# A change to a kernel

A Trainium2 kernel in raw Bass. Each change is traced through the code before it is run; then its result is given, and at the end why.

## The inputs

From the reference program:

~~~python
D_MODEL = 1024
BATCH = 1
SEQ = 1024
DEPTH = 2
DEC_BATCH = 8
DEC_SEQ = 16
PAST_LEN = 1024
CHUNK = 64
Q_BLOCK = 128
N_EVEN = (DEPTH + 1) // 2
N_ODD = DEPTH // 2
DN_ALPHA = (2.0 * DEPTH) ** 0.25
DN_BETA = (8.0 * DEPTH) ** -0.25
LN_EPS = 1e-5
NORM_EPS = 1e-6
ROPE_THETA = 500000.0
MLA_HEADS = 8
MLA_Q_LORA = 256
MLA_KV_LORA = 256
MLA_NOPE = 64
MLA_ROPE = 32
MLA_V = 64
MLA_SCALE = (MLA_NOPE + MLA_ROPE) ** -0.5
RET_HEADS = 8
RET_DK = 64
RET_DV = 64
RET_THETA = 10000.0
GLA_HEADS = 4
GLA_DK = 64
GLA_DV = 128
GLA_LOW_RANK = 16
GLA_GATE_NORM = 16.0
SWA_HEADS = 8
SWA_KV_HEADS = 2
SWA_GROUP = SWA_HEADS // SWA_KV_HEADS
SWA_HD = 64
WINDOW = 128
WINDOW_CHUNKS = WINDOW // CHUNK
SWA_ROT = SWA_HD // 4
SWA_SCALE = SWA_HD ** -0.5
D_FF = 2816
CONV_W = 3
EVEN_SIZES = (MLA_Q_LORA, MLA_KV_LORA, MLA_ROPE, RET_HEADS * RET_DK, RET_HEADS * RET_DK, RET_HEADS * RET_DV, RET_HEADS * RET_DV)
IN_EVEN = sum(EVEN_SIZES)
IN_ODD = sum(ODD_SIZES)
~~~

The reference program's inputs, by name, type and shape:

~~~text
x_prompt: float32 [1, 1024, 1024]
x_sample: float32 [8, 16, 1024]
cache_mla_ckv: float32 [1, 8, 1024, 256]
cache_mla_kpe: float32 [1, 8, 1024, 32]
state_ret: float32 [1, 8, 8, 64, 64]
state_gla: float32 [1, 8, 4, 64, 128]
cache_swa_k: float32 [1, 8, 128, 2, 64]
cache_swa_v: float32 [1, 8, 128, 2, 64]
state_ffn_conv: float32 [2, 8, 2, 5632]
w_in_even: float32 [1, 1024, 2592]
mla_q_norm: float32 [1, 256]
mla_w_uq: float32 [1, 256, 768]
mla_kv_norm: float32 [1, 256]
mla_w_ukv: float32 [1, 256, 1024]
ret_norm: float32 [1, 512]
w_out_even: float32 [1, 1024, 1024]
w_in_odd: float32 [1, 1024, 2320]
gla_w_a2: float32 [1, 16, 256]
gla_b_a: float32 [1, 256]
gla_norm: float32 [1, 512]
swa_sinks: float32 [1, 8]
w_out_odd: float32 [1, 1024, 1024]
ffn_w_up: float32 [2, 1024, 5632]
ffn_conv_w: float32 [2, 3, 5632]
ffn_conv_b: float32 [2, 5632]
ffn_w_down: float32 [2, 2816, 1024]
ln_mix_g: float32 [2, 1024]
ln_mix_b: float32 [2, 1024]
ln_ffn_g: float32 [2, 1024]
ln_ffn_b: float32 [2, 1024]
~~~

## The kernel

This version passes the check below. Parts that the changes do not touch are left out, as marked.

~~~python
from contextlib import contextmanager
import numpy as np
import concourse.bass as bass
from concourse import mybir
F = mybir.dt.float32
R = mybir.dt.float32r
ACT = mybir.ActivationFunctionType
ALU = mybir.AluOpType
AX = mybir.AxisListType
P = 128
D = 1024
KD = D // P
SEQ = 1024
TP = SEQ // P
NT = TP + 1
TOK = NT * P
NB = 8
ST = 16
# ... lines 19 to 21 left out
NORM_EPS = 1e-6
# ... lines 23 to 25 left out
HD = 64
FF = 2816
NJ = FF // P
GRP = 384
# ... lines 30 to 33 left out
        self.eng, self.sem, self.done, self.n, self.i, self.per = eng, sem, 0, 0, None, 0
# ... lines 35 to 39 left out
    def loop(self, count, per):
        self.done, self.n, self.per = self.done + self.n, 0, per
        with self.eng.Fori(0, count) as i:
            self.i = i
            yield i
        assert self.n == per, (str(self.sem), "links in a turn:", self.n)
        self.done, self.n, self.i = self.done + count * per, 0, None
class Ctx:
    def __init__(self, nc, A):
        self.nc, self.A = nc, A
    def sb(self, name, shape, dt=F):
        return self.nc.alloc_sbuf_tensor(name, shape, dt)
    def sem(self, name):
        return self.nc.alloc_semaphore(name=name)
def one(ap, i):
    return ap[bass.ds(i, 1)].squeeze(0)
class Split:
    def __init__(self, c, name, n, width, src, ring=4):
        self.c, self.n, self.width, self.src, self.ring = c, n, width, src, ring
        self.raw = c.sb(name + "_raw", [P, ring, width])
        self.hi = c.sb(name + "_hi", [P, n, width], R)
        self.lo = c.sb(name + "_lo", [P, n, width], R)
        self.ld = [c.sem(f"{name}_loaded{s}") for s in range(ring)]
        self.w_hi = c.sem(name + "_hi_done")
        self.w_split = [c.sem(f"{name}_split_{e}") for e in ("pool", "dve")]
    def load(self, sp, i=0):
        for k in range(self.n):
            sp.wait_ge(self.w_split[k % 2], i * (self.n // 2) + k // 2 + 1)
            sp.dma_start(self.raw[:, k % self.ring, :], self.src(i, k)).then_inc(self.ld[k % self.ring], 16)
    def make_hi(self, act, i=0, ks=None):
        for k in ks or range(self.n):
            act.wait_ge(self.ld[k % self.ring], i * (self.n // self.ring) * 16 + (k // self.ring + 1) * 16)
            self.c.nc.scalar.activation(self.hi[:, k, :], self.raw[:, k % self.ring, :], ACT.Copy).then_inc(self.w_hi, 1)
    def free_slots(self, pool):
        for split in self.w_split:
            pool.sem_inc(split, self.ring // 2)
    def make_lo(self, eng, ops, half, i=0):
        for k in range(half, self.n, 2):
            eng.wait_ge(self.w_hi, i * self.n + k + 1)
            ops.tensor_tensor(self.lo[:, k, :], self.raw[:, k % self.ring, :],
                              self.hi[:, k, :].bitcast(F), ALU.subtract).then_inc(self.w_split[half], 1)
    def wait(self, pe, k, i=0):
        pe.wait_ge(self.w_split[k % 2], i * (self.n // 2) + k // 2 + 1 + self.ring // 2)
def mm3(nc, out, a, b, first, last):
    nc.tensor.matmul(out, a[0], b[0], start=first, stop=False)
    nc.tensor.matmul(out, a[0], b[1], start=False, stop=False)
    return nc.tensor.matmul(out, a[1], b[0], start=False, stop=last)
def project_tile(c, pe, w, t, out, cols, i=0):
    for k in range(KD):
        if t == 0:
            w.wait(pe, k, i)
        xs = slice(t * P, (t + 1) * P)
        last = mm3(c.nc, out, (c.xTh[:, k, xs], c.xTl[:, k, xs]), (w.hi[:, k, cols], w.lo[:, k, cols]),
                   k == 0, k == KD - 1)
    return last
def phase_start(c):
    nc, A = c.nc, c.A
    ld, hi, ms = c.sem("start_loaded"), c.sem("start_hi"), c.sem("start_done")
    raw = c.XM
# ... lines 99 to 121 left out
    nc, A, PS = c.nc, c.A, c.PS
# ... lines 123 to 126 left out
    nrm = c.sb("lat_norm", [P, 512])
    tmp = c.sb("kpe_tmp", [P, GRP])
    prj, ev, tr, tev, kp = (c.sem("lat_" + s) for s in ("projected", "evacuated", "transposed", "latT_ready", "kpe_projected"))
    rs_in, rs_out, nd, ld, outs, dch, ach = (c.sem("lat_" + s) for s in
                                       ("squares", "rstd", "normed", "consts", "stored", "dve", "act"))
# ... lines 132 to 207 left out
    link(nc.vector.tensor_reduce(out=mx, in_=scores, axis=AX.X, op=ALU.max))
    return nc.vector.tensor_scalar(nm, mx, -scale, None, ALU.mult)
def phase_mla_prompt(c, M):
    nc, A, PS = c.nc, c.A, c.PS
# ... lines 212 to 224 left out
    (wvl, wla, wlb, vp, vr, prj, ca, cd, kcp, ap_, ar, sc, nms, ex, tr, ptd, pta, pv, ow, dch) = (c.sem("mla_" + s) for s in names)
# ... lines 226 to 235 left out
    with nc.Block() as block:
# ... lines 237 to 252 left out
        def _(pe):
# ... lines 254 to 261 left out
            with pe.Fori(0, MLA_H // 2) as r:
# ... lines 263 to 298 left out
                def transposes(u):
                    pe.wait_ge(ex, U * r + u + 1)
                    if u:
                        evacuated(u - 1)
                    for b in range(u % TP + 1):
                        last = nc.tensor.transpose(PS[:, 4 + b // 4, tok(b % 4)], Pb[:, u % 2, tok(b)], c.ident[:])
                    last.then_inc(tr, 1)
                def values(u):
                    x, i = u // TP, u % TP
                    pe.wait_ge(ow, U * r + u + 1)
                    for b in range(i + 1):
                        last = nc.tensor.matmul(PS[:, 6, 0:64], PTs[:, u % 2, b, :], V[:, b, bass.ds((2 * r + x) * 64, 64)],
                                                start=b == 0, stop=b == i)
                    last.then_inc(pv, 1)
# ... lines 313 to 375 left out
        def _(dve):
            link = Chain(dve, dch)
            nc.vector.tensor_copy(KTb[64:96, :], M.KT[64:96, 0:SEQ]).then_inc(kcp, 1)
            with link.loop(MLA_H // 2, 78) as r:
                def chunk(x, n):
                    g = CHUNKS[n]
                    dve.wait_ge(prj, 10 * r + 5 * x + n + 1)
                    xs = slice(g * GRP, (g + 1) * GRP)
# ... lines 384 to 415 left out
def phase_mla_sample(c, M):
    nc, A, PS = c.nc, c.A, c.PS
    NK = PAST // P + 1
# ... lines 419 to 430 left out
    (kl0, kl1, ol_, vl, qd, sc, nms, ex, tr, pt, pv, orr, otr, otd, uv, dch) = (c.sem("ms_" + s) for s in names)
    rcd = c.sem("ms_reciprocal")
    kl = (kl0, kl1)
    scored = PS[:, 0:3, :].rearrange("p b n -> p (b n)")[:, 0:NK * P]
# ... lines 435 to 447 left out
    with nc.Block() as block:
# ... lines 449 to 457 left out
        def _(sp):
            sp.dma_start(M.KT[96:97, 0:NB * P], A["mla_own"]).then_inc(ol_, 16)
            def load(b, s):
                sp.dma_start(ckvT[:, s], one(A["c_ckvT"], b)).then_inc(kl[s], 16)
                sp.dma_start(kpeT[s][64:96, 0:PAST], one(A["c_kpeT"], b)).then_inc(kl[s], 16)
# ... lines 463 to 509 left out
        def _(act):
            def step(b, s, now, last1, last2):
                if now:
                    act.wait_ge(nms, b + 1)
                    nc.scalar.activation(Pb[:, s, :], scored, ACT.Exp, bias=nm[:, s:s + 1], scale=MLA_SCALE, accum_out=rs[:, s:s + 1]).then_inc(ex, 1)
                if last1:
                    act.wait_ge(tr, b)
                    nc.scalar.activation(PTs[:, 1 - s, 4:NK, :], PS[:, 4:6, :].rearrange("p b n -> p (b n)")[:, 0:(NK - 4) * P]
                                         .rearrange("p (b n) -> p b n", n=P), ACT.Copy).then_inc(pt, 1)
# ... lines 519 to 526 left out
        def _(dve):
            def prepare(b, s):
# ... lines 529 to 531 left out
                nc.vector.tensor_copy(qpb[64:96, s, :].rearrange("p (h t) -> p h t", h=MLA_H),
                                      M.qpe[64:96, :, bass.ds(b * ST, ST)]).then_inc(qd, 1)
            def step(b, s, now, last1, last2):
                if now:
                    dve.wait_ge(sc, b + 1)
                    nc.vector.tensor_reduce(out=mx[:, s:s + 1], in_=scored, axis=AX.X, op=ALU.max).then_inc(dch, 1)
                    dve.wait_ge(dch, b + 1)
                    nc.vector.tensor_scalar(nm[:, s:s + 1], mx[:, s:s + 1], -MLA_SCALE, None, ALU.mult).then_inc(nms, 1)
                    if not isinstance(b, int) or b + 1 < NB:
                        prepare(b + 1, 1 - s)
                if last2:
                    dve.wait_ge(pv, b - 1)
                    dve.wait_ge(rcd, b - 1)
                    dve.wait_ge(otr, b - 1)
                    nc.vector.tensor_scalar(ol[:], PS[:, 6, 0:256], ri[:, s:s + 1], None, ALU.mult).then_inc(orr, 1)
                if last1:
                    dve.wait_ge(tr, b)
# ... lines 549 to 552 left out
            prepare(0, 0)
            slots(dve, step)
            dve.wait_ge(uv, 1)
            nc.vector.tensor_copy(c.XM[:, TP, 0:512], PS[:, 0, :])
def phase_linear(c, ret, G=None):
    nc, A, PS = c.nc, c.A, c.PS
    tag = "ret" if ret else "gla"
# ... lines 560 to 576 stand in the diff
    vm = c.sb(tag + "_vm", [P, NB, P])
    squares = c.sb(tag + "_squares", [P, NT * P])
    st = c.sb(tag + "_stat", [P, NT * HH])
    nrm = c.sb(tag + "_normw", [P, 512])
    if ret:
# ... lines 582 to 822 stand in the diff
    gaT = c.sb("gaT", [32, TOK])
    wa = c.sb("w_a2", [17, 256])
    g = c.sb("g_log", [P, NT, 256])
    a = c.sb("g_abs", [P, NT, 256])
    names = ("consts", "projected", "gaT_ready", "ones", "logits", "gates", "sums", "sum_read", "steps", "dve", "act", "x")
    (cl, prj, gr, on, lg, gt, su, srd, dn, dch, ach, _) = (c.sem("gate_" + s) for s in names)
    with nc.Block() as block:
        @block.sync
        def _(sp):
            sp.dma_start(wa[:], A["w_a2b"]).then_inc(cl, 16)
            w.load(sp)
            sp.wait_ge(cl, 16)
        @block.gpsimd
        def _(pool):
            w.free_slots(pool)
            w.make_lo(pool, nc.gpsimd, 0)
            nc.gpsimd.memset(gaT[:], 1.0).then_inc(on, 1)
        @block.tensor
        def _(pe):
            for q in range(3):
                xs = slice(q * GRP, (q + 1) * GRP)
                for k in range(KD):
                    w.wait(pe, k)
                    last = mm3(nc, PS[:, q, 0:GRP], (w.hi[:, k, :], w.lo[:, k, :]), (c.xTh[:, k, xs], c.xTl[:, k, xs]), k == 0, k == KD - 1)
                last.then_inc(prj, 1)
            pe.wait_ge(cl, 16)
# ... lines 849 to 867 left out
        def _(act):
            w.make_hi(act)
            act.wait_ge(on, 1)
            for q in range(3):
                act.wait_ge(prj, q + 1)
                nc.scalar.activation(gaT[0:16, q * GRP:(q + 1) * GRP], PS[0:16, q, 0:GRP], ACT.Copy).then_inc(gr, 1)
            act.wait_ge(lg, 1)
            af = a[:].rearrange("p t n -> p (t n)")
            nc.scalar.activation(af, lgp, ACT.Abs).then_inc(ach, 1)
            act.wait_ge(ach, 1)
            nc.scalar.activation(af, af, ACT.Exp, scale=-1.0).then_inc(ach, 1)
# ... lines 879 to 881 left out
            eB = G.eB[:].rearrange("p t n -> p (t n)")
            eN = G.eN[:].rearrange("p t n -> p (t n)")
# ... lines 884 to 902 left out
def phase_swa(c):
    nc, A, PS = c.nc, c.A, c.PS
    W = 384
    NK = NB + 1
    w = Split(c, "swaw", KD, 2 * W, lambda i, k: A["w_swa"][k])
    qk = c.sb("swa_qk", [P, 3, 320])
# ... lines 909 to 917 left out
    ta = c.sb("swa_ta", [P, 5, 16])
    tb = c.sb("swa_tb", [P, 5, 16])
# ... lines 920 to 923 left out
    (cl, chl, prj, qkr, vr, tr, qkT, sc, nms, ex, ptt, ptr, pta, pv, ow, outs, dch, cpy, ko) = (c.sem("swa_" + s) for s in names)
# ... lines 925 to 930 left out
    with nc.Block() as block:
# ... lines 932 to 954 left out
        def _(pe):
            with pe.Fori(0, 2) as i:
                def project(t):
                    xs = slice(t * P, (t + 1) * P)
                    for k in range(KD):
                        if t == 0:
                            w.wait(pe, k)
                        rhs = tuple(part[:, k, bass.ds(i * W, W)] for part in (w.hi, w.lo))
                        last = mm3(nc, PS[:, t % 2, 0:W], (c.xTh[:, k, xs], c.xTl[:, k, xs]), rhs, k == 0, k == KD - 1)
                    last.then_inc(prj, 1)
                def transposes(t):
                    pe.wait_ge(qkr, 9 * i + t + 1)
                    pe.wait_ge(qkT, 9 * i + t + 1)
                    for q in range(2):
                        nc.tensor.transpose(PS[:, 2, q * P:(q + 1) * P], qk[:, t % 3, q * P:(q + 1) * P], c.ident[:])
                    last = nc.tensor.transpose(PS[0:64, 3, 0:P], qk[:, t % 3, 256:320], c.ident[:])
                    last.then_inc(tr, 1)
                def scores(t):
                    pe.wait_ge(qkT, 9 * i + t + 2)
                    for h in range(4):
                        o = PS[:, 4 + h // 2, (h % 2) * 256:(h % 2) * 256 + 256]
                        keys = KT[0:HD + 4, max(t - 1, 0) * P:(t + 1) * P]
                        last = nc.tensor.matmul(o[:, 0:P] if t == 0 else o, QT[0:HD + 4, slot(t), h, :], keys, start=True, stop=True,
                                                skip_group_check=True)
                    last.then_inc(sc, 1)
# ... lines 980 to 989 left out
                def values(t):
                    nb = 1 if t == 0 else 2
                    pe.wait_ge(ptr, UN * i + t + 1)
                    pe.wait_ge(vr, 9 * i + t + 1)
                    for h in range(4):
                        for b in range(nb):
                            last = nc.tensor.matmul(PS[:, 6, h * 64:(h + 1) * 64], PTs[:, t % 2, h * nb + b, :], v[:, t - nb + 1 + b, :],
                                                    start=b == 0, stop=b == nb - 1, skip_group_check=True)
                    last.then_inc(pv, 1)
# ... lines 999 to 1171 left out
        self.ep, self.var, self.std, self.rs, self.nd, self.gd, self.xr = (c.sem(tag + s) for s in names)
# ... lines 1173 to 1206 left out
    nc, A, PS = c.nc, c.A, c.PS
# ... lines 1208 to 1215 left out
    (gl, xl, xu, mt, mh, ml, om, xt, xh, xlo, dch) = (c.sem(tag + s) for s in names)
# ... lines 1217 to 1328 left out
def phase_ffn(c, layer):
    nc, A, PS = c.nc, c.A, c.PS
# ... lines 1331 to 1347 left out
    (cl, la, lb, ld, uh, us, dh, dsp, um, ur, c0, cvd, hl, sk, si, gr, ghd, gs, dm, ad, outs, dch) = (c.sem(tag + s) for s in names)
# ... lines 1349 to 1362 left out
    with nc.Block() as block:
# ... lines 1364 to 1409 left out
        def _(pe):
            def up(j):
                for ab in range(2):
                    pe.wait_ge(us, 2 * j + ab + 1)
                    for q in range(3):
                        ge(pe, ur, 6 * j + 3 * ab + q - 2)
                        xs = slice(q * GRP, (q + 1) * GRP)
# ... lines 1417 to 1478 left out
        def _(dve):
# ... lines 1480 to 1486 left out
            def gate(j):
                dve.wait_ge(si, j + 1)
                dve.wait_ge(cvd, 2 * j + 2)
                ge(dve, gs, j)
                nc.vector.tensor_tensor(gf[:, 0:SEQ], cv[:, 0, 2:US], cv[:, 1, 2:US], ALU.mult)
                new_a, new_b = (cv[:, ab, US:].rearrange("p (b t) -> p b t", b=NB)[:, :, 2:] for ab in range(2))
                nc.vector.tensor_tensor(gf[:, SEQ:].rearrange("p (b t) -> p b t", b=NB), new_a, new_b, ALU.mult).then_inc(gr, 1)
            def add(j, t, par):
# ... lines 1495 to 1518 left out
def phase_ffn_norm(c, layer):
    nc, A, PS = c.nc, c.A, c.PS
# ... lines 1521 to 1524 left out
    (cl, xt, xh, xlo, dch, outs) = (c.sem(tag + s) for s in names)
    dst = A["x1"] if layer == 0 else A["o_y"]
# ... lines 1527 to 1582 left out
def build(nc, A, mask_columns, stages=99):
    c = Ctx(nc, A)
    c.at = mask_columns
    c.xTh = c.sb("xT_hi", [P, KD, TOK], R)
    c.xTl = c.sb("xT_lo", [P, KD, TOK], R)
    c.XM = c.sb("x_or_mix", [P, NT, D])
    c.ident = c.sb("ident", [P, P])
    c.PS = nc.alloc_psum_tensor("psum", [P, 8, 512], F)
# ... lines 1591 to 1618 left out
    if stages > 7:
        with nc.cleanup_on_exit():
            G = Bag()
# ... lines 1622 to 1637 left out
def constants():
    tok = np.arange(P)
# ... lines 1640 to 1643 left out
    tri = (tok[:, None] <= tok[None, :]).astype(np.float32)
# ... lines 1645 to 1654 left out
    for group, members in groups.items():
        rows = max(m[n].shape[0] for n in members)
        parts, at = [], 0
        for n in members:
            full = np.zeros((rows, m[n].shape[1]), np.float32)
            full[:m[n].shape[0]] = m[n]
            cols[n] = at
            at += full.shape[1]
            parts.append(full)
        out[group] = np.concatenate(parts, 1)
    qr = np.zeros((8, 3, 4, P))
    kr = np.zeros((8, NT, P))
    for e in range(2):
        for half in range(2):
            qr[2 * e + half, e] = tok // 64 == half
# ... lines 1670 to 1674 left out
    out["swa_c_rows"] = NEG * (np.arange(NB)[:, None] != np.repeat(np.arange(NB), P)[None, :])
    cos, sin = rope_angles(pos, ROPE, 500000.0)
    out["kpe_tab"] = np.concatenate([cos.T, cos.T, -sin.T, sin.T], 0)
    tiles = lambda a: np.ascontiguousarray(a.reshape(NT, P, -1).transpose(1, 0, 2))
    cos, sin = rope_angles(pos, HD, 10000.0)
    out["ret_cos"] = tiles(np.concatenate([cos, cos], 1))
    out["ret_sin"] = tiles(np.concatenate([-sin, sin], 1))
    cos, sin = rope_angles(pos, HD // 4, 500000.0)
# ... lines 1683 to 1698 stand in the diff
    out = {}
    xs = np.concatenate([f["x_prompt"].reshape(SEQ, D), f["x_sample"].reshape(P, D)])
    out["x_in"] = xs.reshape(NT, P, D)
    out["xT"] = xs.T.reshape(KD, P, TOK).transpose(1, 0, 2).reshape(P, KD * TOK)
    we = f["w_in_even"][0]
    kpe = we[:, 512:544]
    sw = np.concatenate([kpe[:, 16:], kpe[:, :16]], 1)
    out["w_lat"] = np.concatenate([we[:, :512], kpe, sw, kpe, sw], 1).reshape(KD, P, 640)
    parts = [we[:, 544 + 512 * n:544 + 512 * (n + 1)].reshape(D, 4, P) for n in range(4)]
    out["w_ret"] = np.stack(parts, 2).transpose(1, 0, 2, 3).reshape(4, KD, P, 512)
# ... lines 1709 to 1720 left out
    out["state_ret"] = f["state_ret"][0]
# ... lines 1722 to 1758 left out
def returned(o):
# ... lines 1760 to 1763 left out
    kv = []
# ... lines 1765 to 1769 left out
    kp, ks, vp, vs = kv
# ... lines 1771 to 1775 left out
def kernel(**inputs):
# ... lines 1777 to 1781 left out
    A = {n[3:]: nc.dram_tensor(n, a.shape, mybir.dt.from_np(a.dtype), kind="ExternalInput").ap() for n, a in arrays.items()}
    for n, shape in OUTPUTS.items():
        A[n] = nc.dram_tensor(n, shape, F, kind="ExternalOutput").ap()
    A["x1"] = nc.dram_tensor("x_between_layers", (NT, P, D), F, kind="Internal").ap()
# ... lines 1786 to 1788 left out
~~~

## The check

Each version is built for the chip and then run in the instruction-level simulator with its race detector on. The run must end, and the outputs must be finite and agree with the reference within bounds. A version can fail by a data race, a semaphore race, a deadlock, NaN or inf, wrong values, a read of memory that it has not written, or a refusal by the build. The simulator fills memory that was never written with NaN and refuses most reads of bytes that still belong to an earlier tile.

## Change 1, to the kernel above

~~~diff
--- before.py
+++ after.py
@@ -560,17 +560,17 @@
     DK = P if ret else 64
     HH = 2 if ret else 1
     W = 2 * DK + 2 * P
-    w = Split(c, tag + "w", KD, W, lambda i, k: one(A["w_" + tag], i)[k] if not isinstance(i, int) else A["w_" + tag][i, k])
+    w = Split(c, tag + "w", KD, W, lambda i, k: A["w_" + tag][i, k])
     qk = c.sb(tag + "_qk", [P, 3, 2 * DK])
     vz = c.sb(tag + "_v", [P, 4, HH * P])
-    def values(t):
-        return vz[:, t % 4, :].rearrange("p (b d) -> p b d", d=64)[:, 0::3, :] if ret else vz[:, t % 4, :]
-    sg = c.sb(tag + "_gate", [P, NT, P])
+    base = 512 if ret else 0
+    def values(n):
+        return vz[:, n % 4, :].rearrange("p (b d) -> p b d", d=64)[:, 0::3, :] if ret else vz[:, n % 4, :]
+    sg = c.sb(tag + "_gate", [P, 2, NT, P])
     QK = c.sb(tag + "_qkT", [DK, 3, 2, P])
     PT = c.sb(tag + "_pT", [P, 2, HH, P])
     S = c.sb(tag + "_state", [DK, 3, P])
     tS = c.sb(tag + "_kv", [DK, P])
-    os_ = c.sb(tag + "_o", [P, NT, P])
     S0 = c.sb(tag + "_s0", [DK, NB, P])
     SN = c.sb(tag + "_s1", [DK, NB, P])
     Qm = c.sb(tag + "_qTm", [DK, NB, P])
@@ -582,241 +582,306 @@
         rC = c.sb("ret_cos", [P, NT, HD])
         rS = c.sb("ret_sin", [P, NT, HD])
         rp = c.sb("ret_pow", [P, 2, 4 * 4])
-        rG = c.sb("ret_decay", [P, 4, 2, P])
+        rG = c.sb("ret_decay", [P, 4, 2])
+        blk = c.sb("ret_blocks", [P, P])
         ta = c.sb("ret_ta", [P, 4, HD])
         tb = c.sb("ret_tb", [P, 4, HD])
     else:
         Sc = c.sb("gla_sc", [DK, 2, P])
-    names = ("consts", "projected", "qk_ready", "vg_ready", "transposed", "qkT_ready", "scored", "pT_ready", "kv_done", "state_ready",
-             "pv_done", "o_ready", "stats", "rstd", "turn_done", "vm_ready", "s0_loaded", "stored", "s1_ready", "dve", "act", "qm_zero", "s0_free", "sc_ready")
-    (cl, prj, qkr, vgr, tr, qkT, sc, ptr, kv, sr, pv, orr, sti, sto, td, vmr, s0l, outs, s1r, dch, ach, qz, s0f, scr) = (c.sem(f"{tag}_{s}") for s in names)
+    names = ("consts", "projected", "chunk_used", "qk_ready", "vg_ready", "transposed", "qkT_ready", "scored", "pT_ready", "kv_done", "state_ready",
+             "pv_done", "o_ready", "stats", "rstd", "turn_done", "vm_ready", "s0_loaded", "stored", "s1_ready", "dve", "act", "zeroed", "s0_used", "sc_ready", "s1_stored")
+    (cl, prj, cu, qkr, vgr, tr, qkT, sc, ptr, kv, sr, pv, orr, sti, sto, td, vmr, s0l, outs, s1r, dch, ach, qz, s0u, scr, out1) = (c.sem(f"{tag}_{s}") for s in names)
     TURNS = 4
-    N_OUT = 4 if ret else 2
+    TILES = TURNS * NT
     tri = c.masks[:, c.at["TRI"]:c.at["TRI"] + P]
     tris = c.masks[:, c.at["TRIS"]:c.at["TRIS"] + P]
     with nc.Block() as block:
         @block.sync
         def _(sp):
+            w.load(sp, 0)
             sp.dma_start(nrm[:], A[tag + "_norm"].partition_broadcast(P)).then_inc(cl, 16)
             if ret:
                 sp.dma_start(rC[:], A["ret_cos"]).then_inc(cl, 16)
                 sp.dma_start(rS[:], A["ret_sin"]).then_inc(cl, 16)
                 sp.dma_start(rp[:], A["ret_pow"]).then_inc(cl, 16)
                 sp.dma_start(rG[:], A["ret_decay"]).then_inc(cl, 16)
-            with sp.Fori(0, TURNS) as i:
-                w.load(sp, i)
-            sp.wait_ge(outs, 16 * N_OUT * TURNS + 1)
+                sp.dma_start(blk[:], A["ret_blocks"]).then_inc(cl, 16)
+            sp.wait_ge(qz, 1)
+            for i in range(TURNS):
+                if i:
+                    sp.wait_ge(s0u, i)
+                if ret:
+                    for h in range(2):
+                        sp.dma_start(S0[64 * h:64 * h + 64, :, 64 * h:64 * h + 64],
+                                     A["state_ret"][:, 2 * i + h].rearrange("b k v -> k b v")).then_inc(s0l, 16)
+                else:
+                    sp.dma_start(S0[:], A["state_gla"][:, i].rearrange("b k v -> k b v")).then_inc(s0l, 16)
+                if i + 1 < TURNS:
+                    w.load(sp, i + 1)
+                sp.wait_ge(sr, 9 * i + 9)
+                if ret:
+                    for h in range(2):
+                        sp.dma_start(A["o_ret_p"][2 * i + h], S[64 * h:64 * h + 64, TP % 3, 64 * h:64 * h + 64]).then_inc(outs, 16)
+                else:
+                    sp.dma_start(A["o_gla_p"][i], S[:, TP % 3, :]).then_inc(outs, 16)
+                sp.wait_ge(s1r, i + 1)
+                if ret:
+                    for h in range(2):
+                        sp.dma_start(A["o_ret_s"][:, 2 * i + h].rearrange("b k v -> k b v"),
+                                     SN[64 * h:64 * h + 64, :, 64 * h:64 * h + 64]).then_inc(out1, 16)
+                else:
+                    sp.dma_start(A["o_gla_s"][:, i].rearrange("b k v -> k b v"), SN[:]).then_inc(out1, 16)
+            sp.wait_ge(outs, 16 * HH * TURNS)
+            sp.wait_ge(out1, 16 * HH * TURNS)
         @block.gpsimd
         def _(pool):
-            for started in (prj, td, s0f, qkT, ptr, orr, outs):
-                pool.sem_inc(started, 1)
+            w.free_slots(pool)
             nc.gpsimd.memset(S0[:], 0.0)
             nc.gpsimd.memset(vz[:], 0.0)
             nc.gpsimd.memset(Qm[:], 0.0).then_inc(qz, 1)
-            w.free_slots(pool)
-            with pool.Fori(0, TURNS) as i:
-                w.make_lo(pool, nc.gpsimd, 0, i)
+            w.make_lo(pool, nc.gpsimd, 0, 0)
+            for i in range(TURNS):
+                if i + 1 < TURNS:
+                    w.make_lo(pool, nc.gpsimd, 0, i + 1)
                 pool.wait_ge(vgr, 9 * i + 9)
                 for b in range(NB):
                     dst = vm[:, b, :].rearrange("p (h d) -> p h d", h=2) if ret else vm[:, b, :]
                     own = c.masks[:, c.at["OWN8"] + b:c.at["OWN8"] + b + 1]
                     own = own.unsqueeze(2).broadcast_to([P, 2, 64]) if ret else own.broadcast_to([P, P])
-                    last = nc.gpsimd.tensor_tensor(dst, values(TP), own, ALU.mult)
+                    last = nc.gpsimd.tensor_tensor(dst, values(9 * i + TP), own, ALU.mult)
                 last.then_inc(vmr, 1)
         @block.tensor
         def _(pe):
-            with pe.Fori(0, TURNS) as i:
-                def transposes(t):
-                    pe.wait_ge(qkr, 9 * i + t + 1)
-                    pe.wait_ge(qkT, 9 * i + t + 1)
-                    for q in range(HH):
-                        last = nc.tensor.transpose(PS[:, 2, q * P:(q + 1) * P], qk[:, t % 3, q * P:(q + 1) * P], c.ident[:])
-                    last.then_inc(tr, 1)
-                def scores(t):
-                    pe.wait_ge(qkT, 9 * i + t + 2)
-                    pe.wait_ge(ptr, 9 * i + t + 1)
-                    for h in range(HH):
-                        r = slice(64 * h, 64 * h + 64)
-                        last = nc.tensor.matmul(PS[:, 3 + h, 0:P], QK[r, t % 3, 1, :], QK[r, t % 3, 0, :], start=True, stop=True)
-                    last.then_inc(sc, 1)
-                    pe.wait_ge(vgr, 9 * i + t + 1)
-                    kt = qk[:, t % 3, DK:2 * DK]
-                    if t < TP:
-                        pe.wait_ge(sr, 9 * i + t + 1 if t else 9 * i + 1)
-                        nc.tensor.matmul(PS[0:DK, 6, 0:P], kt, values(t), start=True, stop=True).then_inc(kv, 1)
+            def project(n):
+                i, t = n // NT, n % NT
+                xs = slice(t * P, (t + 1) * P)
+                if n >= 2:
+                    pe.wait_ge(qkr, n - 1)
+                    pe.wait_ge(vgr, n - 1)
+                for k in range(KD):
+                    if t == 0:
+                        w.wait(pe, k, i)
+                    last = mm3(nc, PS[:, n % 2, 0:W], (c.xTh[:, k, xs], c.xTl[:, k, xs]), (w.hi[:, k, :], w.lo[:, k, :]),
+                               k == 0, k == KD - 1)
+                    if t == TP and k < KD - 1:
+                        last.then_inc(cu, 1)
+                last.then_inc(prj, 1)
+            def transposes(n):
+                pe.wait_ge(qkr, n + 1)
+                if n:
+                    pe.wait_ge(qkT, n)
+                for q in range(HH):
+                    last = nc.tensor.transpose(PS[:, 2, q * P:(q + 1) * P], qk[:, n % 3, q * P:(q + 1) * P], c.ident[:])
+                last.then_inc(tr, 1)
+            def scores(n):
+                i, t = n // NT, n % NT
+                pe.wait_ge(qkT, n + 1)
+                if n:
+                    pe.wait_ge(ptr, n)
+                for h in range(HH):
+                    r = slice(64 * h, 64 * h + 64)
+                    last = nc.tensor.matmul(PS[:, 3 + h, 0:P], QK[r, n % 3, 1, :], QK[r, n % 3, 0, :], start=True, stop=True)
+                last.then_inc(sc, 1)
+                pe.wait_ge(vgr, n + 1)
+                kt = qk[:, n % 3, DK:2 * DK]
+                if t < TP:
+                    pe.wait_ge(sr, n + 1)
+                    nc.tensor.matmul(PS[0:DK, 6, 0:P], kt, values(n), start=True, stop=True).then_inc(kv, 1)
+                else:
+                    pe.wait_ge(vmr, i + 1)
+                    pe.wait_ge(sr, n + 1)
+                    for g in range(2):
+                        last = nc.tensor.matmul(PS[0:DK, 6 + g, :], kt, vm[:, 4 * g:4 * g + 4, :].rearrange("p b v -> p (b v)"),
+                                                start=True, stop=True)
+                    last.then_inc(kv, 1)
+            def outputs(n):
+                i, t = n // NT, n % NT
+                pe.wait_ge(ptr, n + 1)
+                if n:
+                    pe.wait_ge(orr, n)
+                if t < TP:
+                    if ret:
+                        nc.tensor.matmul(PS[:, 5, 0:P], QK[:, n % 3, 0, :], S[:, n % 3, :], start=True, stop=False)
                     else:
-                        pe.wait_ge(vmr, i + 1)
-                        pe.wait_ge(sr, 9 * i + 9)
-                        for g in range(2):
-                            last = nc.tensor.matmul(PS[0:DK, 6 + g, :], kt, vm[:, 4 * g:4 * g + 4, :].rearrange("p b v -> p (b v)"),
-                                                    start=True, stop=True)
-                        last.then_inc(kv, 1)
-                def outputs(t):
-                    pe.wait_ge(ptr, 9 * i + t + 2)
-                    pe.wait_ge(orr, 9 * i + t + 1)
-                    if t < TP:
-                        if ret:
-                            nc.tensor.matmul(PS[:, 5, 0:P], QK[:, t % 3, 0, :], S[:, t % 3, :], start=True, stop=False)
-                        else:
-                            pe.wait_ge(scr, 8 * i + t + 1)
-                            nc.tensor.matmul(PS[:, 5, 0:P], QK[:, t % 3, 0, :], Sc[:, t % 2, :], start=True, stop=False)
-                    else:
-                        pe.wait_ge(s0l, 16 * HH * (i + 1))
-                        for b in range(NB):
-                            nc.tensor.matmul(PS[:, 5, 0:P], Qm[:, b, :], S0[:, b, :], start=b == 0, stop=False)
-                    for h in range(HH):
-                        last = nc.tensor.matmul(PS[:, 5, 0:P], PT[:, t % 2, h, :], vz[:, t % 4, h * P:(h + 1) * P],
-                                                start=False, stop=h == HH - 1)
-                    last.then_inc(pv, 1)
-                for s in range(NT + 3):
-                    if s < NT:
-                        if s >= 2:
-                            pe.wait_ge(qkr, 9 * i + s - 1)
-                            pe.wait_ge(vgr, 9 * i + s - 1)
-                        project_tile(c, pe, w, s, PS[:, s % 2, 0:W], slice(0, W), i).then_inc(prj, 1)
-                    if 0 <= s - 1 < NT:
-                        transposes(s - 1)
-                    if 0 <= s - 2 < NT:
-                        scores(s - 2)
-                    if 0 <= s - 3 < NT:
-                        outputs(s - 3)
+                        pe.wait_ge(scr, TP * i + t + 1)
+                        nc.tensor.matmul(PS[:, 5, 0:P], QK[:, n % 3, 0, :], Sc[:, n % 2, :], start=True, stop=False)
+                else:
+                    pe.wait_ge(s0l, 16 * HH * (i + 1))
+                    for b in range(NB):
+                        nc.tensor.matmul(PS[:, 5, 0:P], Qm[:, b, :], S0[:, b, :], start=b == 0, stop=False)
+                for h in range(HH):
+                    last = nc.tensor.matmul(PS[:, 5, 0:P], PT[:, n % 2, h, :], vz[:, n % 4, h * P:(h + 1) * P],
+                                            start=False, stop=h == HH - 1)
+                last.then_inc(pv, 1)
+            pe.wait_ge(qz, 1)
+            for s in range(TILES + 3):
+                if s < TILES:
+                    project(s)
+                if 0 <= s - 1 < TILES:
+                    transposes(s - 1)
+                if 0 <= s - 2 < TILES:
+                    scores(s - 2)
+                if 0 <= s - 3 < TILES:
+                    outputs(s - 3)
         @block.scalar
         def _(act):
-            act.wait_ge(qz, 1)
-            with act.Fori(0, TURNS) as i:
-                act.wait_ge(prj, 9 * i + 1)
-                w.make_hi(act, i)
-                act.wait_ge(s0f, i + 1)
-                if ret:
-                    for h in range(2):
-                        act.dma_start(S0[64 * h:64 * h + 64, :, 64 * h:64 * h + 64],
-                                      A["state_ret"][:, bass.ds(2 * i + h, 1)].squeeze(1).rearrange("b k v -> k b v")).then_inc(s0l, 16)
-                else:
-                    act.dma_start(S0[:], A["state_gla"][:, bass.ds(i, 1)].squeeze(1).rearrange("b k v -> k b v")).then_inc(s0l, 16)
-                act.wait_ge(td, i + 1)
-                for s in range(NT + 3):
-                    if s < NT:
-                        act.wait_ge(prj, 9 * i + s + 2)
-                        src = PS[:, s % 2, 2 * DK:2 * DK + P]
-                        nc.scalar.activation(values(s), src.rearrange("p (h d) -> p h d", h=2) if ret else src, ACT.Copy)
-                        nc.scalar.activation(sg[:, s, :], PS[:, s % 2, 2 * DK + P:W], ACT.Silu).then_inc(vgr, 1)
-                    if 0 <= s - 1 < NT:
-                        t = s - 1
-                        act.wait_ge(tr, 9 * i + t + 1)
-                        if t == TP:
-                            nc.scalar.activation(Qm[:].rearrange("p b (c t) -> p (b c) t", t=ST)[:, 0::NB + 1, :],
-                                                 PS[0:DK, 2, 0:P].rearrange("p (b t) -> p b t", t=ST), ACT.Copy)
-                        if ret:
-                            nc.scalar.activation(QK[:, t % 3], PS[:, 2, 0:2 * P].rearrange("p (q n) -> p q n", q=2), ACT.Copy).then_inc(qkT, 1)
+            def make_hi(i, ks):
+                for k in ks:
+                    if i:
+                        if k < KD - 1:
+                            act.wait_ge(cu, (KD - 1) * (i - 1) + k + 1)
                         else:
-                            nc.scalar.activation(QK[:, t % 3, 0, :], PS[0:64, 2, 0:P], ACT.Copy)
-                            nc.scalar.activation(QK[:, t % 3, 1, :], PS[64:128, 2, 0:P], ACT.Copy).then_inc(qkT, 1)
-                    if 0 <= s - 3 < NT:
-                        t = s - 3
-                        act.wait_ge(pv, 9 * i + t + 1)
-                        nc.scalar.activation(os_[:, t, :], PS[:, 5, 0:P], ACT.Copy).then_inc(orr, 1)
+                            act.wait_ge(prj, 9 * i)
+                    w.make_hi(act, i, (k,))
+            def finish_stats(i):
                 act.wait_ge(sti, i + 1)
                 nc.scalar.activation(st[:], st[:], ACT.Ln).then_inc(ach, 1)
                 act.wait_ge(ach, i + 1)
                 nc.scalar.activation(st[:], st[:], ACT.Exp, scale=-0.5).then_inc(sto, 1)
-                act.wait_ge(sr, 9 * i + 9)
-                if ret:
-                    for h in range(2):
-                        act.dma_start(one(A["o_ret_p"], 2 * i + h), S[64 * h:64 * h + 64, TP % 3, 64 * h:64 * h + 64]).then_inc(outs, 16)
-                else:
-                    act.dma_start(one(A["o_gla_p"], i), S[:, TP % 3, :]).then_inc(outs, 16)
-                act.wait_ge(s1r, i + 1)
-                if ret:
-                    for h in range(2):
-                        act.dma_start(A["o_ret_s"][:, bass.ds(2 * i + h, 1)].squeeze(1).rearrange("b k v -> k b v"),
-                                      SN[64 * h:64 * h + 64, :, 64 * h:64 * h + 64]).then_inc(outs, 16)
-                else:
-                    act.dma_start(A["o_gla_s"][:, bass.ds(i, 1)].squeeze(1).rearrange("b k v -> k b v"), SN[:]).then_inc(outs, 16)
+            act.wait_ge(qz, 1)
+            make_hi(0, range(KD))
+            for s in range(TILES + 3):
+                nxt = s // NT + 1
+                roll = s % NT == TP and nxt < TURNS
+                if roll:
+                    make_hi(nxt, range(4))
+                if s < TILES:
+                    n, i, t = s, s // NT, s % NT
+                    act.wait_ge(prj, n + 1)
+                    if t == 0 and i >= 2:
+                        act.wait_ge(td, i - 1)
+                    src = PS[:, n % 2, 2 * DK:2 * DK + P]
+                    nc.scalar.activation(values(n), src.rearrange("p (h d) -> p h d", h=2) if ret else src, ACT.Copy)
+                    nc.scalar.activation(sg[:, i % 2, t, :], PS[:, n % 2, 2 * DK + P:W], ACT.Silu).then_inc(vgr, 1)
+                if 0 <= s - 1 < TILES:
+                    n, t = s - 1, (s - 1) % NT
+                    act.wait_ge(tr, n + 1)
+                    if t == TP:
+                        nc.scalar.activation(Qm[:].rearrange("p b (c t) -> p (b c) t", t=ST)[:, 0::NB + 1, :],
+                                             PS[0:DK, 2, 0:P].rearrange("p (b t) -> p b t", t=ST), ACT.Copy)
+                    if ret:
+                        nc.scalar.activation(QK[:, n % 3], PS[:, 2, 0:2 * P].rearrange("p (q n) -> p q n", q=2), ACT.Copy).then_inc(qkT, 1)
+                    else:
+                        nc.scalar.activation(QK[:, n % 3, 0, :], PS[0:64, 2, 0:P], ACT.Copy)
+                        nc.scalar.activation(QK[:, n % 3, 1, :], PS[64:128, 2, 0:P], ACT.Copy).then_inc(qkT, 1)
+                if roll:
+                    make_hi(nxt, range(4, KD))
+                if 0 <= s - 3 < TILES:
+                    n, i, t = s - 3, (s - 3) // NT, (s - 3) % NT
+                    act.wait_ge(pv, n + 1)
+                    nc.scalar.activation(c.XM[:, t, base + P * i:base + P * (i + 1)], PS[:, 5, 0:P], ACT.Copy).then_inc(orr, 1)
+                if s >= NT + 4 and (s - 4) % NT == 0:
+                    finish_stats((s - 4) // NT - 1)
+            finish_stats(TURNS - 1)
         @block.vector
         def _(dve):
             link = Chain(dve, dch)
-            dve.wait_ge(cl, 80 if ret else 16)
-            with link.loop(TURNS, 55 if ret else 42) as i:
-                w.make_lo(dve, nc.vector, 1, i)
-                hs = lambda ap: ap.unsqueeze(1).broadcast_to([P, 4, ap.shape[-1]])
-                def rotate(t):
-                    dve.wait_ge(vgr, 9 * i + t + 1)
+            hs = lambda ap: ap.unsqueeze(1).broadcast_to([P, 4, ap.shape[-1]])
+            def make_lo(i, ks):
+                for k in ks:
+                    dve.wait_ge(w.w_hi, i * KD + k + 1)
+                    nc.vector.tensor_tensor(w.lo[:, k, :], w.raw[:, k % w.ring, :], w.hi[:, k, :].bitcast(F),
+                                            ALU.subtract).then_inc(w.w_split[1], 1)
+            def rotate(n):
+                i, t = n // NT, n % NT
+                dve.wait_ge(vgr, n + 1)
+                if ret:
+                    src = PS[:, n % 2, 0:256].rearrange("p (h d) -> p h d", h=4)
+                    nc.vector.tensor_tensor(ta[:], src, hs(rC[:, t, :]), ALU.mult)
+                    nc.vector.tensor_tensor(tb[:, :, 0:32], src[:, :, 32:64], hs(rS[:, t, 0:32]), ALU.mult)
+                    link(nc.vector.tensor_tensor(tb[:, :, 32:64], src[:, :, 0:32], hs(rS[:, t, 32:64]), ALU.mult))
+                    link(nc.vector.tensor_tensor(ta[:], ta[:], tb[:], ALU.add))
+                    pw = rp[:, t // TP, 4 * i:4 * i + 4].unsqueeze(2).broadcast_to([P, 4, HD])
+                    link(nc.vector.tensor_tensor(qk[:, n % 3, :].rearrange("p (h d) -> p h d", h=4), ta[:], pw, ALU.mult))
+                    dve.sem_inc(qkr, 1)
+                else:
+                    nc.vector.scalar_tensor_tensor(qk[:, n % 3, 0:64], PS[:, n % 2, 0:64], 64 ** -0.5,
+                                                   G.eB[:, t, 64 * i:64 * i + 64], ALU.mult, ALU.mult)
+                    nc.vector.tensor_tensor(qk[:, n % 3, 64:128], PS[:, n % 2, 64:128], G.eN[:, t, 64 * i:64 * i + 64],
+                                            ALU.mult).then_inc(qkr, 1)
+            def mask_and_state(n):
+                i, t = n // NT, n % NT
+                dve.wait_ge(sc, n + 1)
+                m = (tris if t == TP else tri).unsqueeze(1).broadcast_to([P, HH, P])
+                nc.vector.tensor_tensor(PT[:, n % 2], PS[:, 3:3 + HH, 0:P], m, ALU.mult).then_inc(ptr, 1)
+                if t < TP:
+                    if not ret:
+                        d = i * 24 + 3 * t
+                        nc.vector.tensor_scalar(Sc[:, n % 2, :], S[:, n % 3, :], G.dec[:, d:d + 1], None, ALU.mult).then_inc(scr, 1)
+                    dve.wait_ge(kv, n + 1)
+                    if t == 1 and i:
+                        dve.wait_ge(outs, 16 * HH * i)
                     if ret:
-                        src = PS[:, t % 2, 0:256].rearrange("p (h d) -> p h d", h=4)
-                        nc.vector.tensor_tensor(ta[:], src, hs(rC[:, t, :]), ALU.mult)
-                        nc.vector.tensor_tensor(tb[:, :, 0:32], src[:, :, 32:64], hs(rS[:, t, 0:32]), ALU.mult)
-                        link(nc.vector.tensor_tensor(tb[:, :, 32:64], src[:, :, 0:32], hs(rS[:, t, 32:64]), ALU.mult))
-                        link(nc.vector.tensor_tensor(ta[:], ta[:], tb[:], ALU.add))
-                        pw = rp[:, t // TP, bass.ds(4 * i, 4)].unsqueeze(2).broadcast_to([P, 4, HD])
-                        link(nc.vector.tensor_tensor(qk[:, t % 3, :].rearrange("p (h d) -> p h d", h=4), ta[:], pw, ALU.mult))
-                        dve.sem_inc(qkr, 1)
+                        link(nc.vector.tensor_tensor(tS[:], PS[:, 6, 0:P], S[:, n % 3, :], ALU.add))
+                        link(nc.vector.scalar_tensor_tensor(S[:, (n + 1) % 3, :], tS[:], rG[:, i, 0:1], blk[:], ALU.mult, ALU.mult))
                     else:
-                        nc.vector.scalar_tensor_tensor(qk[:, t % 3, 0:64], PS[:, t % 2, 0:64], 64 ** -0.5,
-                                                       G.eB[:, t, bass.ds(64 * i, 64)], ALU.mult, ALU.mult)
-                        link(nc.vector.tensor_tensor(qk[:, t % 3, 64:128], PS[:, t % 2, 64:128],
-                                                G.eN[:, t, bass.ds(64 * i, 64)], ALU.mult))
-                        dve.sem_inc(qkr, 1)
-                def scale_state(t):
-                    link(nc.vector.tensor_scalar(Sc[:, t % 2, :], S[:, t % 3, :], G.dec[:, bass.ds(i * 24 + 3 * t, 1)], None, ALU.mult))
-                    dve.sem_inc(scr, 1)
-                def mask_and_state(t):
-                    dve.wait_ge(sc, 9 * i + t + 1)
-                    m = (tris if t == TP else tri).unsqueeze(1).broadcast_to([P, HH, P])
-                    nc.vector.tensor_tensor(PT[:, t % 2], PS[:, 3:3 + HH, 0:P], m, ALU.mult).then_inc(ptr, 1)
-                    if t < TP:
-                        if not ret:
-                            scale_state(t)
-                        dve.wait_ge(kv, 9 * i + t + 1)
-                        if ret:
-                            link(nc.vector.tensor_tensor(tS[:], PS[:, 6, 0:P], S[:, t % 3, :], ALU.add))
-                            link(nc.vector.tensor_tensor(S[:, (t + 1) % 3, :], tS[:], rG[:, bass.ds(i, 1), 0, :].squeeze(1), ALU.mult))
-                        else:
-                            link(nc.vector.tensor_scalar(tS[:], PS[0:DK, 6, 0:P], G.dec[:, bass.ds(i * 24 + 3 * t + 1, 1)], None, ALU.mult))
-                            link(nc.vector.scalar_tensor_tensor(S[:, (t + 1) % 3, :], S[:, t % 3, :], G.dec[:, bass.ds(i * 24 + 3 * t + 2, 1)],
-                                                                tS[:], ALU.mult, ALU.add))
+                        link(nc.vector.tensor_scalar(tS[:], PS[0:DK, 6, 0:P], G.dec[:, d + 1:d + 2], None, ALU.mult))
+                        link(nc.vector.scalar_tensor_tensor(S[:, (n + 1) % 3, :], S[:, n % 3, :], G.dec[:, d + 2:d + 3],
+                                                            tS[:], ALU.mult, ALU.add))
+                    dve.sem_inc(sr, 1)
+                else:
+                    dve.wait_ge(kv, n + 1)
+                    dve.wait_ge(s0l, 16 * HH * (i + 1))
+                    if i:
+                        dve.wait_ge(out1, 16 * HH * i)
+                    link(nc.vector.tensor_tensor(SN[:].rearrange("p b v -> p (b v)"), PS[0:DK, 6:8, :].rearrange("p b n -> p (b n)"),
+                                                 S0[:].rearrange("p b v -> p (b v)"), ALU.add))
+                    if i + 1 < TURNS:
+                        link(nc.vector.memset(S[:, 0, :], 0.0))
                         dve.sem_inc(sr, 1)
+                    if ret:
+                        full, g = SN[:].rearrange("p b v -> p (b v)"), rG[:, i, 1:2]
+                        nc.vector.tensor_scalar(full, full, g, None, ALU.mult).then_inc(s1r, 1)
                     else:
-                        dve.wait_ge(kv, 9 * i + 9)
-                        dve.wait_ge(s0l, 16 * HH * (i + 1))
-                        dve.wait_ge(outs, 16 * N_OUT * i + 1)
-                        link(nc.vector.tensor_tensor(SN[:].rearrange("p b v -> p (b v)"), PS[0:DK, 6:8, :].rearrange("p b n -> p (b n)"),
-                                                     S0[:].rearrange("p b v -> p (b v)"), ALU.add))
-                        if ret:
-                            g = rG[:, bass.ds(i, 1), 1, :].broadcast_to([P, NB, P])
-                        else:
-                            g = G.decs[:, bass.ds(NB * i, NB)].unsqueeze(2).broadcast_to([DK, NB, P])
-                        link(nc.vector.tensor_tensor(SN[:], SN[:], g, ALU.mult))
-                        dve.sem_inc(s1r, 1)
-                        dve.wait_ge(pv, 9 * i + 9)
-                        dve.sem_inc(s0f, 1)
-                dve.wait_ge(outs, 16 * N_OUT * i + 1)
-                link(nc.vector.memset(S[:, 0, :], 0.0))
-                dve.sem_inc(sr, 1)
-                for s in range(NT + 2):
-                    if s < NT:
-                        rotate(s)
-                    if s >= 2:
-                        mask_and_state(s - 2)
-                dve.wait_ge(orr, 9 * i + 9 + 1)
-                o = os_[:].rearrange("p t (h d) -> p (t h) d", h=HH)
-                dv = P // HH
-                stb = st[:].unsqueeze(2).broadcast_to([P, NT * HH, dv])
+                        g = G.decs[:, NB * i:NB * i + NB].unsqueeze(2).broadcast_to([DK, NB, P])
+                        nc.vector.tensor_tensor(SN[:], SN[:], g, ALU.mult).then_inc(s1r, 1)
+            dv = P // HH
+            stb = st[:].rearrange("p (t h) -> p t h", h=HH).unsqueeze(3).broadcast_to([P, NT, HH, dv])
+            big = squares[:].rearrange("p (t h d) -> p t h d", h=HH, d=dv)
+            def turn_out(i):
+                return c.XM[:, :, base + P * i:base + P * (i + 1)]
+            def centre(i):
+                dve.wait_ge(orr, 9 * i + 9)
+                dve.wait_ge(pv, 9 * i + 9)
+                dve.sem_inc(s0u, 1)
+                o = turn_out(i).rearrange("p t (h d) -> p t h d", h=HH)
                 if ret:
                     link(nc.vector.tensor_reduce(out=st[:], in_=o, axis=AX.X, op=ALU.add))
                     link(nc.vector.tensor_scalar(st[:], st[:], -1.0 / dv, None, ALU.mult))
                     link(nc.vector.tensor_tensor(o, o, stb, ALU.add))
-                big = squares[:].rearrange("p (h d) -> p h d", d=dv)
+            def spread(i):
+                o = turn_out(i).rearrange("p t (h d) -> p t h d", h=HH)
                 link(nc.vector.tensor_tensor(big, o, o, ALU.mult))
                 link(nc.vector.tensor_reduce(out=st[:], in_=big, axis=AX.X, op=ALU.add))
-                link(nc.vector.tensor_scalar(st[:], st[:], 1.0 / dv, NORM_EPS, ALU.mult, ALU.add))
-                dve.sem_inc(sti, 1)
+                nc.vector.tensor_scalar(st[:], st[:], 1.0 / dv, NORM_EPS, ALU.mult, ALU.add).then_inc(sti, 1)
+            def gate(i):
                 dve.wait_ge(sto, i + 1)
-                link(nc.vector.tensor_tensor(o, o, stb, ALU.mult))
-                nw = nrm[:, bass.ds(P * i, P)].unsqueeze(1).broadcast_to([P, NT, P])
-                link(nc.vector.tensor_tensor(os_[:], os_[:], nw, ALU.mult))
-                base = 512 if ret else 0
-                link(nc.vector.tensor_tensor(c.XM[:, :, bass.ds(P * i + base, P)], os_[:], sg[:], ALU.mult))
-                dve.sem_inc(td, 1)
+                o = turn_out(i)
+                oh = o.rearrange("p t (h d) -> p t h d", h=HH)
+                nw = nrm[:, P * i:P * (i + 1)].unsqueeze(1).broadcast_to([P, NT, P])
+                link(nc.vector.tensor_tensor(oh, oh, stb, ALU.mult))
+                link(nc.vector.tensor_tensor(o, o, nw, ALU.mult))
+                nc.vector.tensor_tensor(o, o, sg[:, i % 2], ALU.mult).then_inc(td, 1)
+            nc.vector.memset(S[:, 0, :], 0.0).then_inc(sr, 1)
+            make_lo(0, range(1, KD, 2))
+            dve.wait_ge(cl, 96 if ret else 16)
+            for s in range(TILES + 2):
+                nxt = s // NT + 1
+                roll = s % NT == TP and nxt < TURNS
+                if roll:
+                    make_lo(nxt, (1, 3))
+                if s < TILES:
+                    rotate(s)
+                if s >= 2:
+                    mask_and_state(s - 2)
+                if roll:
+                    make_lo(nxt, (5, 7))
+                if s >= NT + 3:
+                    i, p = (s - 3) // NT - 1, (s - 3) % NT
+                    if p < 3:
+                        (centre, spread, gate)[p](i)
+            for part in (centre, spread, gate):
+                part(TURNS - 1)
 def phase_gates(c, G):
     nc, A, PS = c.nc, c.A, c.PS
     w = Split(c, "wga", KD, P, lambda i, k: A["w_ga"][k])
@@ -1683,16 +1748,17 @@
     out["swa_tab"] = tiles(np.concatenate([cos, cos, -sin, sin], 1))
     gamma = np.log(1.0 - 2.0 ** (-5.0 - np.arange(8)))
     pw = np.zeros((P, 2, 4, 4))
-    gd = np.zeros((P, 4, 2, P))
+    gd = np.zeros((P, 4, 2))
     for kind, (local, length) in enumerate(((tok, P), (tok % ST, ST))):
         for pair in range(4):
             for h in range(2):
                 g = gamma[2 * pair + h]
                 pw[:, kind, pair, h] = np.exp(g * (local + 1))
                 pw[:, kind, pair, 2 + h] = np.exp(-g * (local + 1)) * HD ** -0.5
-                gd[64 * h:64 * h + 64, pair, kind, 64 * h:64 * h + 64] = np.exp(g * length)
+                gd[64 * h:64 * h + 64, pair, kind] = np.exp(g * length)
     out["ret_pow"] = pw.reshape(P, 2, 16)
     out["ret_decay"] = gd
+    out["ret_blocks"] = (tok[:, None] // 64 == tok[None, :] // 64)
     return {n: np.ascontiguousarray(a, dtype=np.float32) for n, a in out.items()}, cols
 def layout(x):
     f = {n: np.asarray(a) for n, a in x.items()}
~~~

### Trace

1. Hunks.
 - Setup: `w` takes integer indices; `values(n)` uses `n % 4`; `sg` gains two halves; `os_` goes; `rG` shrinks to [P,4,2]; `blk` is added; semaphores `cu`, `s0u`, `out1` appear and `s0f` goes.
 - sync: loads weights, constants and S0, and stores both states.
 - gpsimd: memsets, even `lo` halves, `vm`.
 - tensor: 36 tiles in one skewed stream over banks 0/1, 2, 3/4, 5, 6/7.
 - scalar: `hi`, `vz`, `sg`, `QK`, `Qm`, `XM`, statistics.
 - vector: odd `lo` halves, `qk`, `PT`, `S`, `SN`, and in-place normalisation in `XM`.
 - constants: `ret_decay` per partition, new `ret_blocks`.

2. Constants. There are six retention loads, nrm, rC, rS, rp, rG and blk, and 6·16 = 96 equals `dve.wait_ge(cl, 96 if ret else 16)`. Only DVE reads them, after that wait. `gd[64h:64h+64, pair, kind]` holds the old per-row factor, and `blk` restores the zero off-diagonal blocks: `(tS * rG[:, i, 0:1]) * blk`. The scalar is [P,1] fp32, which the Trainium skill's Vector page allows. SN loses its mask, but only diagonal blocks are stored. Values agree.

3. Weight ring, turn 0. `free_slots` gives each split semaphore 2. Loads k=0..3 need 1,1,2,2, so they start. Load k=4 needs 3, that is `lo` of k=0, which frees slot 0. ACT waits `qz`, then makes all eight `hi`; Pool and DVE make `lo`. PE waits `k//2+3`, up to 6 = 2+4. Consistent.

4. Weight ring, turn 1. Load k=0 needs 5 and k=2 needs 6, both reached when turn 0 ends its splits; k=4 needs 7, which is `lo(1,0)`. Can ACT overwrite `hi[k]` too early? For k<7 it waits `cu` ≥ 7(i-1)+k+1, raised by project(8)'s third matmul of chunk k; for k=7 it waits `prj` ≥ 9, project(8)'s end. PE matmuls complete in order, per the TensorE page. `lo` waits `w_hi`, so it inherits that order.

5. Roll deadlock at s=8. ACT does hi 0..3 (needs project(8), which needs only `qkr`, `vgr` ≥ 7), evacuates tile 8, copies transposes of tile 7 (`tr` 8, needing `qkr` 8 from DVE's s=7), then hi 4..7. DVE does lo 1,3, rotate(8), mask_and_state(6), then lo 5,7. PE's scores(6) needs `qkT` 7 and `ptr` 6, both earlier. Loads 4..7 need lo 0..3, already possible. Project(9) then gets all splits. No cycle. Pool places `make_lo` of turn 1 before `vm` of turn 0, while `vmr` is first needed at s=10, after project(9); that is safe.

6. SP order. For i=1 it waits `s0u` 1 (DVE s=12), loads S0, then blocks in `w.load(2)` until s=17. Does anything need SP between? Tile 10's `outs` ≥ 16·HH and tile 17's `out1` ≥ 16·HH concern turn-0 stores, issued before. Turn 2 repeats with `s0u` 2 at s=21. Last turn: no weight load; final waits 16·HH·4 match four turns of HH stores.

7. State ring. `sr` is 1 after the first memset, n+2 after tile n, the last tile excepted. The final state of turn i is the write of tile 9i+7 at slot (9i+8)%3 = 2 = `TP % 3`, with `sr` = 9i+9. Slot 2 is next written by tile 9(i+1)+1, guarded by `if t == 1 and i`. The memset of slot 0 at tile 8: outputs(6) reads slot 0 at PE s=9, and `kv` 9 comes from scores(8) at s=10. Ordered. Tile 9 then reads slot 9%3 = 0.

8. Does GLA's `Sc` read of S[:,0] at tile 0 follow the initial memset? No link separates them. DVE's later `lo` increments `w_split[1]`, PE waits on it, then `prj`, `vgr` and DVE's wait follow; an in-order queue's later completion covers the memset. The path closes. In later turns the memset is linked.

9. PSUM.
 - Banks 0/1: project(n) waits `qkr`, `vgr` ≥ n-1, so tile n-2 is read out; `rotate` waits `vgr` n+1, so ACT and DVE never meet there. In GLA `then_inc(qkr)` sits on the second reader of a FIFO queue.
 - Bank 2: `qkT` n. Banks 3/4: `ptr` n. Bank 5: `orr` n.
 - Banks 6/7: `sr` n+1, incremented after the linked read, and at tile 8 after the linked SN add.

10. Other rings.
 - vz slot n%4: outputs(n-4) is at PE s=n-1, before project(n), and ACT waits `prj` n+1. Pool's read of tile 8 precedes `vmr`, which precedes project(12).
 - qk slot n%3: scores(n-3) is at s=n-1. QK: outputs(n-3) is at s=n, before transposes(n) at s=n+1. PT and Sc slot n%2: outputs(n-2) at s=n+1 precedes scores(n) at s=n+2.
 - Qm and vm: rewritten after tile 17, read at s=10 and 11.
 - S0: `s0u` comes after `pv` 9i+9 and the linked SN add. SN: guarded by `out1`.

11. Normalisation moved into `XM`. ACT writes columns base+128i for each t; `centre` waits `orr` 9i+9. The columns are those written before the change, and later ACT writes use other columns. `st` is handed over by `sti`, and returned by `sto` before gate. DVE runs centre, spread, gate at s=12,13,14; ACT runs finish_stats(0) at s=13, after vgr 14 and the work DVE needs. Gate at s=14 finds `sto` 1. Later triples 21–23 and 30–32 meet ACT's 22 and 31; turn 3 closes after both loops. `sg` half reuse: tile 18 waits `td` 1, gate(0), done at s=14.

12. Shapes. `tensor_reduce` now takes [P,9,HH,dv] into the flat [P,9·HH] `st`; order (t,h) and element count agree. Whether the builder insists on equal ranks is not printed. The tensor_tensor operands have three free dimensions, so they fit. Broadcast `stb` has strides (HH,1,0). In-place operands coincide exactly.

13. Chain outside a loop: its call body is left out; the constructor sets `i` to None with `per` 0, as for unlooped use. SBUF in retention: minus 4608 and 4064 bytes, plus 4608 and 512; GLA is level. Semaphores rise by two per phase.

14. Weighing. No race, starved wait or wrong index appears. The riskiest new access is ACT overwriting `hi` while the last projection reads it, closed by `act.wait_ge(cu, (KD - 1) * (i - 1) + k + 1)` and `act.wait_ge(prj, 9 * i)`. What remains is the reduce's rank and the unseen chain body. The forecast is a pass.

Verdict before the run: it passes the check (chance of passing: 84 in 100).

### Result

The version passed the check. It also gave the right result on a Trainium2 chip.

## Why change 1 passed

A near version failed with a data race:

~~~text
PsumBankConflict: PSUM bank conflict (core 0): Activation READ(psum) and the earlier DVE READ(psum) both use PSUM bank 0, partitions 0-31, and nothing orders them: the earlier instruction is DVE instruction #523 and engine Activation is only synchronized with DVE instructions through #521.
Prior Instruction I-4813 : DVE TensorTensor out=[dt.float32@ret_tb_set:[[256, 128], [64, 4], [1, 32]]] in=[dt.float32@psum_set+32:[[4096, 128], [64, 4], [1, 32]], dt.float32@ret_sin_set:[[576, 128], [0, 4], [1, 32]]] op=AluOpType.mult 
[cut]
~~~

From that version to this one (the hunks that bear on the fault; 4 others are left out):

~~~diff
--- before.py
+++ after.py
@@ -785,5 +785,5 @@
             def rotate(n):
                 i, t = n // NT, n % NT
-                dve.wait_ge(prj, n + 1)
+                dve.wait_ge(vgr, n + 1)
                 if ret:
                     src = PS[:, n % 2, 0:256].rearrange("p (h d) -> p h d", h=4)
~~~

The near version broke at banks 0/1, where a projected tile has two readers. ACT copies the value and gate columns out of `PS[:, n % 2, ...]`; DVE's `rotate` reads the query and key columns of the same bank.

The PSUM page has ACT and DVE reads of one bank and quadrant collide even at disjoint columns, so the two engines need an order, not just separate addresses.

`dve.wait_ge(vgr, n + 1)` gives it: `vgr` is raised by ACT's Silu, its last read of that tile. For tile n+2, ACT waits `prj` n+3, and `project(n + 2)` waits `qkr` n+1, so `rotate(n)` has finished with the bank.

The near version had `dve.wait_ge(prj, n + 1)` there. After `prj`, both engines could read at once. Its message names an ACT read and DVE #523, a multiply from `psum_set+32` into `ret_tb_set`, which is `rotate`'s first `tb` product; ACT was ordered only through #521. The ACT read is likely the same tile's `values` copy or Silu.

The earlier kernel's `rotate` also waited `vgr`. The rule comes from the message and the PSUM page, and the order from the code.

The trace in hindsight. Step 9 decided it: "`rotate` waits `vgr` n+1, so ACT and DVE never meet there" is the exact line whose near variant failed. The recounts hold: six constant loads give 96; `cu` reaches 7 per turn; `sr` is 9i+9 at the last prompt state; `td` 1 guards tile 18; SBUF in retention is level but for 512 − 4064 bytes.

Step 12's open doubt, the rank of `tensor_reduce`'s input against flat `st`, is settled by the build and run. Step 13 rested on the left-out body of the chain outside a loop, also settled. Step 14 named the `hi` overwrite as the riskiest access; the `cu` and `prj` waits do close it, but the near run shows the shared bank as the place a neighbouring version broke.

To carry over. When two engines evacuate parts of one PSUM bank in the same quadrant, check that the second waits on the first's completion rather than on the matmul's semaphore, since disjoint columns in one bank and quadrant still conflict.
